# A change to a kernel

A Trainium2 kernel in raw Bass. Each change is traced through the code before it is run; then its result is given, and at the end why.

## The inputs

From the reference program:

~~~python
D_MODEL = 2048
BATCH = 1
SEQ = 512
DEPTH = 1
DEC_BATCH = 8
DEC_SEQ = 1
PAST_LEN = 256
PAGE_SIZE = 128
HEAD_DIM = 64
N_HEADS = 16
D_ATTN = N_HEADS * HEAD_DIM
D_CONV = D_MODEL - D_ATTN
CONV_W = 3
DIL_STEPS = 128
DILATIONS = (1, 4, 16)
WINDOWS = tuple(DIL_STEPS * d for d in DILATIONS)
W_MAX = max(WINDOWS)
N_BUCKETS = 32
MAX_EXACT = N_BUCKETS // 2
MAX_DIST = W_MAX
D_FF = ((8 * D_MODEL + 2) // 3 + 255) // 256 * 256
D_PLE = 256
EPS = 1e-6
SPLITS = [D_ATTN, 2 * D_ATTN, 3 * D_ATTN, 3 * D_ATTN + D_CONV, 3 * D_ATTN + 2 * D_CONV]
D_IN = 3 * D_ATTN + 3 * D_CONV
kernel_name = "hymba_dilated_swa_shortconv_step"
_drawn_inputs = setup_inputs
def setup_inputs(seed: int = 0) -> dict:
    key = jax.random.key(seed)
    ks = jax.random.split(key, 24)
    f32 = jnp.float32
    nrm = lambda k, shape, s=1.0: jax.random.normal(k, shape, f32) * s
    gain = lambda k, shape: 1.0 + 0.05 * jax.random.normal(k, shape, f32)
    L_buf = min(W_MAX, PAST_LEN)
    return {
        "x_prompt": nrm(ks[0], (BATCH, SEQ, D_MODEL)),
        "x_sample": nrm(ks[1], (DEC_BATCH, DEC_SEQ, D_MODEL)),
        "p_prompt": nrm(ks[2], (DEPTH, BATCH, SEQ, D_PLE)),
        "p_sample": nrm(ks[3], (DEPTH, DEC_BATCH, DEC_SEQ, D_PLE)),
        "cache_k": nrm(ks[4], (DEPTH, DEC_BATCH, L_buf, N_HEADS, HEAD_DIM)),
        "cache_v": nrm(ks[5], (DEPTH, DEC_BATCH, L_buf, N_HEADS, HEAD_DIM)),
        "state_conv": nrm(ks[6], (DEPTH, DEC_BATCH, CONV_W - 1, D_CONV)),
        "rel_bias": nrm(ks[7], (N_BUCKETS, N_HEADS), 0.5),
        "g_mix": gain(ks[8], (DEPTH, D_MODEL)),
        "w_in": nrm(ks[9], (DEPTH, D_MODEL, D_IN), D_MODEL ** -0.5),
        "q_norm": gain(ks[10], (DEPTH, HEAD_DIM)),
        "k_norm": gain(ks[11], (DEPTH, HEAD_DIM)),
        "conv_w": nrm(ks[12], (DEPTH, CONV_W, D_CONV), CONV_W ** -0.5),
        "g_attn_out": gain(ks[13], (DEPTH, D_ATTN)),
        "g_conv_out": gain(ks[14], (DEPTH, D_CONV)),
        "w_out": nrm(ks[15], (DEPTH, D_ATTN + D_CONV, D_MODEL), (D_ATTN + D_CONV) ** -0.5),
        "g_ffn": gain(ks[16], (DEPTH, D_MODEL)),
        "w_gate": nrm(ks[17], (DEPTH, D_MODEL, D_FF), D_MODEL ** -0.5),
        "w_up": nrm(ks[18], (DEPTH, D_MODEL, D_FF), D_MODEL ** -0.5),
        "w_down": nrm(ks[19], (DEPTH, D_FF, D_MODEL), D_FF ** -0.5),
        "g_ple": gain(ks[20], (DEPTH, D_MODEL)),
        "w_ple_gate": nrm(ks[21], (DEPTH, D_MODEL, D_MODEL), D_MODEL ** -0.5),
        "w_ple_proj": nrm(ks[22], (DEPTH, D_PLE, D_MODEL), D_PLE ** -0.5),
    }
def setup_inputs(seed=0):
    import zlib
    import numpy as np
    out = dict(_drawn_inputs(seed))
    spreads = {}
    factors = {'g_ple': 21.502}
    for name, (base, spread) in spreads.items():
        noise = np.random.default_rng([zlib.crc32(name.encode()), seed]).standard_normal(out[name].shape)
        drawn = base * np.exp(spread * noise) if base else spread * noise
        out[name] = __import__('jax').numpy.asarray(drawn.astype(out[name].dtype))
    for name, factor in factors.items():
        out[name] = (out[name] * factor).astype(out[name].dtype)
    return out
~~~

## The kernel

This version passes the check below. Parts that the changes do not touch are left out, as marked.

~~~python
from contextlib import ExitStack
import numpy as np
import concourse.bass as bass
from concourse import mybir
F32 = mybir.dt.float32
F32R = mybir.dt.float32r
ALU = mybir.AluOpType
ACT = mybir.ActivationFunctionType
X = mybir.AxisListType.X
P = 128
D_MODEL, SEQ, DEC, PAST = 2048, 512, 8, 256
HEADS, HD = 16, 64
D_ATTN = HEADS * HD
D_CONV = D_MODEL - D_ATTN
D_FF, D_PLE = 5632, 256
BUCKETS, MAX_EXACT, MAX_DIST = 32, 16, 2048
DIL_STEPS, DILATIONS = 128, (1, 4, 16)
EPS = 1e-6
MASKED = -1e30
T = SEQ + DEC
HALF = T // 2
KT = D_MODEL // P
KA = D_ATTN // P
KC = D_CONV // P
QB = SEQ // P
KU = 8
UNIT = KU * P
RAW, HILO = 2, 4
KP2 = KT // 2
EARLY = KP2 // 2
FT = D_FF // P
PAIRS = FT
TURN = 4
DOWN = ((4,), (7, 7), (8, 7), (6, 5))
CHUNKS = len(DOWN)
KCACHE = PAST // P
KP = D_PLE // P
BIAS_W = 640
ROW_W = PAST + 1
V_, K_, Q_, H_, C_, B_ = 2 * D_ATTN, D_ATTN, 0, 3 * D_ATTN, 3 * D_ATTN + 2 * D_CONV, 3 * D_ATTN + D_CONV
KINDS = (V_, K_, Q_, H_, C_, B_)
PAIR_UNITS = 2 * len(KINDS)
U_CONV = KA * PAIR_UNITS
U_ATTN = U_CONV + KT
U_G = U_ATTN + KT
G_UNITS = 7 * PAIRS
U_D = U_G + G_UNITS
U_CHUNK = [U_D + KT * sum(len(d) for d in DOWN[:c]) for c in range(CHUNKS)]
U_PLE = U_D + KT * sum(len(d) for d in DOWN)
F_CHUNK = [sum(sum(d) for d in DOWN[:c]) for c in range(CHUNKS + 1)]
PT = 4
U_GATE = U_PLE + KT // PT
T_CONV = KA * len(KINDS)
T_ATTN = T_CONV + KT
T_D = T_ATTN + KT
T_PLE = T_D + CHUNKS * KT
T_GATE = T_PLE + KT
ROWS = dict(mix=0, ffn=KT, ple=2 * KT, attn=3 * KT, conv=3 * KT + KA, taps=3 * KT + KA + KC)
ROWS["q"] = ROWS["taps"] + 3 * KC
ROWS["k"] = ROWS["q"] + 1
N_ROWS = ROWS["k"] + 1
SQ_X = KT
SQ_CONV = SQ_X + 2 * (KC + KA - 1)
SQ_ATTN = SQ_X + 2 * (KC + KA)
SQ_FFN = SQ_ATTN + 2 * KT
SQ_PLE = SQ_FFN + 2 * KT
N_X, N_CONV, N_ATTN, N_FFN, N_PLE = range(1, 6)
CONSTANTS = 13
PIECES = 8
XP = KT // PIECES
START_SPLITS = (2, 5, 9, 12)
X_OF = (0, 3, 1, 4, 5, 6, 2)
Z_, X_, Y_, W_ = (0, 0), (0, 1), (1, 0), (1, 1)
BANK_OF = (Z_, X_, Z_, Y_, W_, X_, Y_)
# ... lines 75 to 82 left out
    for x in range(BIAS_W):
        if count[x]:
            table[bucket[x], x] = 1.0
            table[BUCKETS, x] = np.log(float(count[x]))
        else:
            table[BUCKETS, x] = MASKED
    return table
class Span:
    def __init__(self, first, per=0, turn=0):
        assert first % HILO == 0 and per % HILO == 0
        self.first, self.per, self.turn = first, per, turn
    def count(self, u):
        return self.turn * self.per + (self.first + u + 1)
    def landed(self, u):
        first = self.first - G_UNITS if self.first >= U_D else self.first
        return self.turn * (16 * self.per // RAW) + 16 * ((first + u) // RAW + 1)
def build(nc, x_prompt, x_sample, p_prompt, p_sample, cache_k, cache_v, state_conv, rel_bias, g_mix,
          w_in, q_norm, k_norm, conv_w, g_attn_out, g_conv_out, w_out, g_ffn, w_gate, w_up, w_down,
          g_ple, w_ple_gate, w_ple_proj, table,
          y_prompt, y_sample, k_prompt, v_prompt, conv_prompt, k_sample, v_sample, conv_sample):
    w_in, w_out, w_gate, w_up, w_down = w_in[0], w_out[0], w_gate[0], w_up[0], w_down[0]
    w_ple_gate, w_ple_proj = w_ple_gate[0], w_ple_proj[0]
    xt_dram = nc.dram_tensor("xt_dram", (P, KT, T), F32, kind="Internal").ap()
    bias_dram = nc.dram_tensor("bias_dram", (HEADS, BIAS_W), F32, kind="Internal").ap()
    skew_dram = nc.dram_tensor("skew_dram", (HEADS, P, SEQ), F32, kind="Internal").ap()
    row_dram = nc.dram_tensor("row_dram", (KA, DEC, 2, ROW_W), F32, kind="Internal").ap()
    h_dram = nc.dram_tensor("h_dram", (P, KT, T), F32, kind="Internal").ap()
    f_dram = nc.dram_tensor("f_dram", (P, FT, 2, T), F32R, kind="Internal").ap()
    ctx = ExitStack()
    def sem(name):
        return ctx.enter_context(nc.semaphore(name))
    def sb(name, shape, dt=F32, scope=None):
        return (scope or ctx).enter_context(nc.sbuf_tensor(name, shape, dt))
    wraw = sb("wraw", [P, RAW, UNIT])
    whi = sb("whi", [P, HILO, UNIT], F32R)
    wlo = sb("wlo", [P, HILO, UNIT], F32R)
    cols = sb("cols", [P, N_ROWS])
    ident = sb("ident", [P, P])
    ones = sb("ones", [P, P])
    rstd = sb("rstd", [P, T])
    gsq = sb("gsq", [P, T])
    tmp = sb("tmp", [P, 4, T])
    headsum = sb("headsum", [P, P])
    half_mask = sb("half_mask", [P, 2])
    state_t = sb("state_t", [P, KC, 2 * DEC])
    row = tmp[0:2 * DEC, 3, 0:ROW_W]
    conv, gate_t, sq, qk_rstd = (tmp[:, n, :] for n in range(4))
    res, act_t, acc_h = tmp[:, 0:2, :], tmp[:, 2, :], tmp[:, 3, :]
    lower = ExitStack()
    slots_a = sb("slots_a", [P, KT // 2, 2, T], F32R, lower)
    hid = sb("hid", [P, KT, T], scope=lower)
    mixers = ExitStack()
    sums = sb("sums", [P, 2, T], scope=mixers)
    first_slots = ExitStack()
    slots_c = sb("slots_c", [P, KT // 2, 2, T], F32R, first_slots)
# ... lines 138 to 201 left out
    sig_t = sb("sig_t", [P, 2, T], scope=upper)
# ... lines 203 to 205 left out
    after = ExitStack()
# ... lines 207 to 214 left out
    def block_22(n):
        return blocks[:, 3 + n % 2, :]
    def mixed(t):
        return (slots_c if t < KT // 2 else slots_a)[:, t % (KT // 2), :, :]
    def f_slot(c, n):
        if c == 0:
            return slots_b[:, 15 + n, :, :]
        if c == 2:
            return slots_b[:, 4 + n, :, :]
        return slots_a[:, n, :, :] if n < 8 else slots_b[:, 19 + n - 8 if n < 10 else n - 10, :, :]
    def ple_slot(t):
        return slots_b[:, t + 1, :, :]
    def p_slot(t):
        return slots_b[:, 17 + t, :, :]
    def x_parts(p):
        return (xa_hi, xa_lo, p) if p < EARLY else (xb_hi, xb_lo, p - EARLY)
    acc = ctx.enter_context(nc.psum_tensor("acc", [P, 2, 2, 512], F32))
    aux = ctx.enter_context(nc.psum_tensor("aux", [P, 4, 512], F32))
    BANK_S, BANK_D, BANK_T, BANK_O = range(4)
    def halves(tile):
        return tile.rearrange("p (h t) -> p h t", h=2)
    def bank(at):
        return acc[:, at[0], at[1], 0:HALF]
    def pair_of(tile):
        return tile.rearrange("p n (h t) -> p n h t", h=2)
    def acc_of(slot):
        return acc[:, slot, :, 0:HALF]
# ... lines 242 to 244 left out
    s_wlo = sem("weights_split")
    s_unit = sem("unit_multiplied")
    s_read = sem("product_read")
# ... lines 248 to 277 left out
    s_h = sem("h_tile_summed")
    s_sig, s_f, s_fhi = sem("sigmoid"), sem("hidden_step"), sem("hidden_hi")
    d_h = [sem(f"h_stored{g}") for g in range(4)]
    d_fhi, d_flo = sem("hidden_hi_stored"), [sem(f"hidden_lo_stored{i}") for i in range(2)]
    l_f = [sem(f"hidden_landed{c}") for c in range(CHUNKS)]
# ... lines 283 to 285 left out
    s_sum, s_cp, s_ev, s_c11, s_sc = (sem("blocks_added"), sem("products_copied"), sem("products_combined"),
                                      sem("corner_combined"), sem("pair_scaled"))
# ... lines 288 to 292 left out
    FIRST = Span(0)
    block = ctx.enter_context(nc.Block())
    @block.sync
    def _(sp):
        def load(at, u, w, k0, nk, col, width=P):
            if not (at.first + u < RAW):
                sp.wait_ge(s_wlo, at.count(u) - RAW)
                sp.sem_inc(s_freed, 1)
            sp.dma_start(wraw[:, u % RAW, 0:nk * width].rearrange("p (k m) -> p k m", k=nk),
                         w[k0 * P:(k0 + nk) * P, bass.ds(col, width)].rearrange("(k p) m -> p k m", p=P)
                         ).then_inc(landed[u % RAW], 16)
        def pair(at, j):
            for n, kind in enumerate(KINDS):
                load(at, 2 * n, w_in, 0, KU, j * P + kind)
                load(at, 2 * n + 1, w_in, KU, KU, j * P + kind)
# ... lines 308 to 312 left out
        for part, m0 in enumerate((KT // 2, 0)):
# ... lines 314 to 321 left out
        def block(to, w, row, parity, col, landed_at):
            sp.dma_start(to.rearrange("q (p m) -> q p m", m=P),
                         w[:, bass.ds(col + row * P, P)].rearrange("(p j q) m -> j q p m", j=2, q=P)[parity]
                         ).then_inc(landed_at, 16)
        def block_pair(i, first=False, last=False):
            for e, w in enumerate((w_gate, w_up)):
                if not (first and e == 0):
                    sp.wait_ge(s_sum, i * 8 + 4 * e)
                    sp.sem_inc(s_freed, 1)
                block(block_11, w, 0, 0, i * (2 * P), l_11)
                block(block_21, w, 1, 0, i * (2 * P), l_21)
                if first and e == 0:
                    block(block_22(0), w, 1, 1, i * (2 * P), l_22[0])
                block(block_12, w, 0, 1, i * (2 * P), l_12)
                if last and e == 1:
                    continue
                if not (first and e == 0):
                    sp.wait_ge(s_wlo, i * 14 + (U_G + 7 * e - 7 + 5))
                    sp.sem_inc(s_freed, 1)
                if e == 0:
                    block(block_22(1), w_up, 1, 1, i * (2 * P), l_22[1])
                else:
                    block(block_22(0), w_gate, 1, 1, i * (2 * P) + 2 * P, l_22[0])
        sp.wait_ge(s_o, 2 * KA)
        sp.wait_ge(s_out, 4 * KA)
        block_pair(0, first=True)
        with sp.Fori(1, PAIRS // 2 - 1) as i:
            block_pair(i)
        block_pair(PAIRS // 2 - 1, last=True)
        for c, sizes in enumerate(DOWN):
            if len(sizes) == 1:
                with sp.Fori(0, KT // 4) as i:
                    at = Span(U_CHUNK[c], 4, i)
                    for b in range(4):
                        load(at, b, w_down, F_CHUNK[c], sizes[0], i * (4 * P) + b * P)
            else:
                with sp.Fori(0, KT // 2) as i:
                    at = Span(U_CHUNK[c], 4, i)
                    for b in range(2):
                        load(at, b, w_down, F_CHUNK[c], sizes[0], i * (2 * P) + b * P)
                    for b in range(2):
                        load(at, 2 + b, w_down, F_CHUNK[c] + sizes[0], sizes[1], i * (2 * P) + b * P)
        for i in range(KT // PT):
            load(Span(U_PLE), i, w_ple_proj, 0, KP, i * PT * P, PT * P)
        with sp.Fori(0, KT // 2) as i:
            at = Span(U_GATE, 4, i)
            for b in range(2):
                load(at, 2 * b, w_ple_gate, 0, KU, i * (2 * P) + b * P)
                load(at, 2 * b + 1, w_ple_gate, KU, KU, i * (2 * P) + b * P)
    @block.tensor
    def _(pe):
        mm = nc.tensor.matmul
        def unit(at, u, operand, tiles, slot, first, last, ready=None, between=None):
            pe.wait_ge(s_wlo, at.count(u))
            for n, kt in enumerate(tiles):
                if between:
                    between(n)
                if ready:
                    pe.wait_ge(ready[0], ready[1] + n)
                w_h = whi[:, u % HILO, n * P:(n + 1) * P]
                w_l = wlo[:, u % HILO, n * P:(n + 1) * P]
                x = operand(kt)
                begin, end = first and n == 0, last and n == len(tiles) - 1
                for h in range(2):
                    mm(acc[:, slot, h, 0:HALF], w_h, x[:, 0, h * HALF:(h + 1) * HALF], start=begin, stop=False)
                for h in range(2):
                    mm(acc[:, slot, h, 0:HALF], w_h, x[:, 1, h * HALF:(h + 1) * HALF], start=False, stop=False)
                for h in range(2):
                    done = mm(acc[:, slot, h, 0:HALF], w_l, x[:, 0, h * HALF:(h + 1) * HALF], start=False, stop=end)
            done.then_inc(s_unit, 1)
        def spread_sum(lhs, tile):
            for h in range(2):
                done = mm(aux[:, BANK_S + h, 0:HALF], lhs[:, :], tile[:, h * HALF:(h + 1) * HALF], start=True, stop=True)
            return done
        def products(out, hi, lo, rhi, rlo, begin, end):
            mm(out, hi, rhi, start=begin, stop=False)
            mm(out, hi, rlo, start=False, stop=False)
            return mm(out, lo, rhi, start=False, stop=end)
# ... lines 400 to 516 left out
        def transpose_x(t):
            if t % XP == 0:
                pe.wait_ge(l_x[t // XP], 16)
            if t >= 4:
                pe.wait_ge(s_xt, t - 3)
            for b in range(QB):
                done = nc.tensor.transpose(aux[:, t % 4, b * P:(b + 1) * P], x_nat[:, b, t * P:(t + 1) * P], ident[:, :])
            done.then_inc(s_tr0, 1)
        def transpose_later(n):
            transpose_x(KU + n)
# ... lines 527 to 553 left out
        at = Span(U_CONV)
# ... lines 555 to 575 left out
        def triples(w, u, pairs, ready=False):
            to = bank(BANK_OF[u])
            for p in pairs:
                if ready:
                    pe.wait_ge(s_xp, p + 1)
                hi, lo, n = x_parts(p)
                w_h = whi[:, w % HILO, p * P:(p + 1) * P]
                w_l = wlo[:, w % HILO, p * P:(p + 1) * P]
                mm(to, w_h, hi[:, n, X_OF[u], :], start=p == 0, stop=False)
                mm(to, w_h, lo[:, n, X_OF[u], :], start=False, stop=False)
                done = mm(to, w_l, hi[:, n, X_OF[u], :], start=False, stop=p == KP2 - 1)
            return done
        def gate_up(at, it, r, fresh=False):
            first = fresh and r == 0
            if first:
                for u in (0, 1, 3):
                    pe.wait_ge(s_wlo, at.count(u))
                    if u != 1:
                        pe.wait_ge(s_read, T_D - 1 + u // 3)
                    triples(u, u, range(EARLY), ready=True)
            for u in range(7):
                w = 7 * r + u
                pe.wait_ge(s_wlo, at.count(w))
                if not first:
                    if u == 0:
                        pe.wait_ge(s_cp, it * 8 + 2 * r)
                    if u == 1:
                        pe.wait_ge(s_ev, it * 24 + (6 * r - 2))
                    if u == 3:
                        pe.wait_ge(s_ev, it * 24 + 6 * r)
                if u == 2:
                    pe.wait_ge(s_cp, it * 8 + (2 * r + 1))
                if u == 5:
                    pe.wait_ge(s_ev, it * 24 + (6 * r + 1))
                if u == 6:
                    pe.wait_ge(s_ev, it * 24 + (6 * r + 2))
                begun = first and u in (0, 1, 3)
                done = triples(w, u, range(EARLY if begun else 0, KP2), ready=begun)
                done.then_inc(s_unit, 1)
                if first and u == 1:
                    pe.wait_ge(s_sqs, SQ_FFN)
# ... lines 617 to 622 left out
        def transpose_p():
            pe.wait_ge(l_p, 32)
            for t in range(KP):
                for q in range(QB):
                    nc.tensor.transpose(aux[:, BANK_T + t, q * P:(q + 1) * P], p_nat[:, q, t * P:(t + 1) * P],
                                        ident[:, :])
            for t in range(KP):
                done = nc.tensor.transpose(aux[:, BANK_S, t * DEC:(t + 1) * DEC],
                                           ps_nat[:, t * P:(t + 1) * P], ident[0:DEC, 0:DEC])
            done.then_inc(s_ptr, 1)
        def down_units(c, part):
            n0 = sum(DOWN[c][:part])
            return lambda n: f_slot(c, n), range(n0, n0 + DOWN[c][part])
        pe.wait_ge(l_f[0], 16 * DOWN[0][0])
        for b in range(4):
            if b < 2:
                pe.wait_ge(s_ev, 6 * PAIRS - 2 * (1 - b))
            if b == 0:
                pe.wait_ge(s_cp, 2 * PAIRS)
            else:
                pe.wait_ge(s_read, T_D + b - 1)
            unit(Span(U_D), b, *down_units(0, 0), b % 2, True, True)
        with pe.Fori(1, KT // 4) as i:
            for b in range(4):
                pe.wait_ge(s_read, i * 4 + (T_D + b - 1))
                unit(Span(U_D, 4, i), b, *down_units(0, 0), b % 2, True, True)
        for c in range(1, CHUNKS):
            pe.wait_ge(l_f[c], 16 * sum(DOWN[c]))
            if c == CHUNKS - 1:
                transpose_p()
            with pe.Fori(0, KT // 2) as i:
                at = Span(U_CHUNK[c], 4, i)
                for b in range(2):
                    pe.wait_ge(s_read, i * 2 + (T_D + c * KT + b - 1))
                    unit(at, b, *down_units(c, 0), b, True, False)
                for b in range(2):
                    unit(at, 2 + b, *down_units(c, 1), b, False, True)
        at = Span(U_PLE)
        for i in range(KT // PT):
            pe.wait_ge(s_wlo, at.count(i))
            for n in range(PT):
                m = i * PT + n
# ... lines 665 to 667 left out
                for kt in range(KP):
                    at_n = slice((kt * PT + n) * P, (kt * PT + n + 1) * P)
                    for h in range(2):
                        done = products(acc[:, m % 2, h, 0:HALF], whi[:, i % HILO, at_n], wlo[:, i % HILO, at_n],
                                        p_slot(kt)[:, 0, h * HALF:(h + 1) * HALF],
                                        p_slot(kt)[:, 1, h * HALF:(h + 1) * HALF],
                                        kt == 0, kt == KP - 1)
                done.then_inc(s_unit if n == PT - 1 else s_pm, 1)
        pe.wait_ge(s_x, 3 * KT)
        pe.wait_ge(s_sqs, SQ_PLE)
        spread_sum(ones, acc_h).then_inc(s_nsum, 1)
        def transpose_y(n):
            pe.wait_ge(s_y, n * 2)
            nc.tensor.transpose(aux[0:DEC, BANK_D, 0:P], y_t[:, SEQ:T], ident[:, :])
            for b in range(QB):
                done = nc.tensor.transpose(aux[:, BANK_S, b * P:(b + 1) * P], y_t[:, b * P:(b + 1) * P], ident[:, :])
            done.then_inc(s_ytr, 1)
# ... lines 685 to 703 left out
    def _(act):
        on = nc.scalar.activation
        def split(at, u, width=UNIT):
            act.wait_ge(landed[u % RAW], at.landed(u))
            if not (at.first + u < HILO):
                act.wait_ge(s_unit, at.count(u) - HILO)
            on(whi[:, u % HILO, 0:width], wraw[:, u % RAW, 0:width], ACT.Copy).then_inc(s_whi, 1)
        def root_of(tile, width):
            return on(halves(tile[:, :]), aux_sum, ACT.Sqrt, bias=EPS, scale=1.0 / width)
# ... lines 713 to 730 left out
        def q_hi(j):
            act.wait_ge(s_qk, 2 * j + 2)
            on(qhi[:, :], q_t[:, 0:SEQ], ACT.Copy).then_inc(s_qkhi, 1)
# ... lines 734 to 772 left out
        def pair(at, j, a, last=False):
# ... lines 774 to 786 left out
        def conv_hi(c):
            operand_hi(c, hid[:, KA + c, :], ROWS["conv"] + c).then_inc(s_xhi, 1)
        def operand_hi(m, source, gain):
            return on(mixed(m)[:, 0, :], source, ACT.Copy, scale=cols[:, gain:gain + 1])
# ... lines 791 to 800 left out
        def square_x(t):
            if t >= 4:
                act.wait_ge(s_sqs, t - 3)
            act.wait_ge(s_xt, t + 1)
            on(tmp[:, t % 4, :], hid[:, t, :], ACT.Square).then_inc(s_xsq, 1)
# ... lines 806 to 823 left out
        at = Span(U_CONV)
# ... lines 825 to 861 left out
        def half_scaled(p):
            act.wait_ge(s_h, KT + 2 * p + 2)
            if p >= 2:
                act.wait_ge(s_parts, 4 * (p - 1))
            g0 = ROWS["ffn"] + 2 * p
            on(b12[:, p % 2, :], hid[:, 2 * p, HALF:T], ACT.Copy, scale=cols[:, g0:g0 + 1]).then_inc(s_b12, 1)
        def parts_hi(p):
            hi, _, n = x_parts(p)
            g0 = ROWS["ffn"] + 2 * p
            on(hi[:, n, 0, :], hid[:, 2 * p, 0:HALF], ACT.Copy, scale=cols[:, g0:g0 + 1])
            on(hi[:, n, 1:3, :], halves(hid[:, 2 * p + 1, :]), ACT.Copy, scale=cols[:, g0 + 1:g0 + 2])
            act.wait_ge(s_parts, 4 * p + 4)
            on(hi[:, n, 3:6, :], parts[p % 2][:, 0:3, :], ACT.Copy)
            on(hi[:, n, 6, :], parts[p % 2][:, 3, :], ACT.Copy, scale=-1.0).then_inc(s_xphi, 1)
# ... lines 876 to 889 left out
        def gate_up(at, it, r, fresh=False, last=False):
# ... lines 891 to 928 left out
        def hidden_hi(i, source):
            act.wait_ge(s_f, i * 3 + 2)
            on(sig_t[:, :, :].bitcast(F32R), source, ACT.Copy).then_inc(s_fhi, 1)
# ... lines 932 to 940 left out
        def first_copy(i, b):
            m = i * 4 + b
            act.wait_ge(s_unit, m + (U_D + 1))
            on(halves(hid[:, m, :]), acc_of(b % 2), ACT.Copy).then_inc(s_read, 1)
# ... lines 945 to 973 left out
        def copy_y(n, slot):
            act.wait_ge(s_ytr, n)
            on(y_nat[:, slot, :, :], aux[:, BANK_S, :].rearrange("p (b f) -> p b f", b=QB), ACT.Copy).then_inc(s_ycp, 1)
            on(ys_nat[:, slot, :], aux[0:DEC, BANK_D, 0:P], ACT.Copy).then_inc(s_ycp, 1)
# ... lines 978 to 1003 left out
    def _(dve):
        V = nc.vector
        def split(at, u, width=UNIT):
            dve.wait_ge(s_whi, at.count(u))
            V.tensor_tensor(wlo[:, u % HILO, 0:width], wraw[:, u % RAW, 0:width],
                            whi[:, u % HILO, 0:width].bitcast(F32), ALU.subtract).then_inc(s_wlo, 1)
        def scaled(out, slot, by):
            return V.tensor_tensor(halves(out), acc_of(slot), halves(by[:, :]), ALU.mult)
        def operand_lo(m, source, gain):
            return V.scalar_tensor_tensor(mixed(m)[:, 1, :], source, cols[:, gain:gain + 1],
                                          mixed(m)[:, 0, :].bitcast(F32), ALU.mult, ALU.subtract)
# ... lines 1015 to 1089 left out
        def keys_times_q(e):
            part = kv.rearrange("p (b t) f -> p b t f", t=KCACHE)[:, 4 * e:4 * e + 4, :, :]
            return V.tensor_tensor(part, part, aux[:, BANK_D, :].rearrange("p (b f) -> p b f", b=4)
                                   .unsqueeze(2).broadcast_to([P, 4, KCACHE, P]), ALU.mult)
        def norm_q(j):
            norm_head(q_t, ROWS["q"], 2 * j + 1)
            V.tensor_copy(qkv_s[:, 0, :], q_t[:, SEQ:T]).then_inc(s_cols, 1)
            V.tensor_copy(qkv_s[:, 2, :], v_t[:, SEQ:T]).then_inc(s_cols, 1)
            dve.wait_ge(s_vhi, j + 1)
            V.tensor_tensor(vlo[:, :, :], v_nat[:, :, :], vhi[:, :, :].bitcast(F32), ALU.subtract).then_inc(s_v2, 1)
            dve.wait_ge(s_qkhi, 2 * j + 2)
            V.tensor_tensor(qlo[:, :], q_t[:, 0:SEQ], qhi[:, :].bitcast(F32), ALU.subtract).then_inc(s_qk2, 1)
# ... lines 1102 to 1144 left out
                def tap(t):
                    return cols[:, bass.ds(j + (ROWS["taps"] + t * KC), 1)]
# ... lines 1147 to 1167 left out
        def norm_head(tile, gain, n):
            dve.wait_ge(s_root, n + 1)
            V.reciprocal(qk_rstd[:, :], qk_rstd[:, :]).then_inc(s_inv, 1)
            dve.wait_ge(s_inv, n + 1)
            V.scalar_tensor_tensor(tile[:, :], tile[:, :], cols[:, gain:gain + 1], qk_rstd[:, :],
                                   ALU.mult, ALU.mult).then_inc(s_qk, 1)
            dve.wait_ge(s_qk, n + 1)
        def pair(at, j, a, last=False):
            for g in range(PAIR_UNITS):
                split(at, g + HILO)
                if a is not None:
                    attention(a, g)
                heads(j, a, g, last)
                if last and g == 10:
                    for c in range(KC - 1):
                        conv_lo(c)
        def conv_lo(c):
            dve.wait_ge(s_xhi, KT + c + 1)
            operand_lo(c, hid[:, KA + c, :], ROWS["conv"] + c).then_inc(s_x, 1)
# ... lines 1187 to 1209 left out
        at = Span(U_CONV)
# ... lines 1211 to 1235 left out
        def block_sum(at, it, r, n):
# ... lines 1237 to 1252 left out
            if n == 4:
                dve.wait_ge(s_wlo, at.count(7 * r + 3))
                out, a, b = sum_1, block_11, block_21
            V.tensor_tensor(out, a, b, ALU.add).then_inc(s_sum, 1)
        def block_lo(at, r, v):
            w = 7 * r + v
            source = (block_11, sum_2, block_12, sum_1, block_22(r), sum_1, sum_2)[v]
            dve.wait_ge(s_whi, at.count(w))
            V.tensor_tensor(wlo[:, w % HILO, :], source, whi[:, w % HILO, :].bitcast(F32), ALU.subtract
                            ).then_inc(s_wlo, 1)
        def blocks_ahead(at, it, r, v):
            if v == 0:
                block_sum(at, it, r, 1)
                block_sum(at, it, r, 2)
            if v == 2:
                block_sum(at, it, r, 3)
            if v == 4:
                block_sum(at, it, r, 4)
            block_lo(at, r, v)
        def parts_added(p):
            if p >= 2:
                dve.wait_ge(s_xp, p - 1)
            dve.wait_ge(s_b12, p + 1)
            dve.wait_ge(s_h, KT + 2 * p + 2)
            g0 = cols[:, ROWS["ffn"] + 2 * p:ROWS["ffn"] + 2 * p + 1]
            g1 = cols[:, ROWS["ffn"] + 2 * p + 1:ROWS["ffn"] + 2 * p + 2]
# ... lines 1279 to 1307 left out
        for m in range(KT):
            dve.wait_ge(s_unit, m + (U_ATTN + 1))
            dve.wait_ge(s_h, m + KT)
            scaled(act_t[:, :], m % 2, rstd_attn).then_inc(s_read, 1)
            dve.wait_ge(s_read, m + (T_ATTN + 1))
            V.tensor_tensor(hid[:, m, :], act_t[:, :], hid[:, m, :], ALU.add).then_inc(s_h, 1)
            if m + HILO < KT:
                split(Span(U_ATTN), m + HILO)
# ... lines 1316 to 1325 left out
        def hidden_last(i, gate_set):
            dve.wait_ge(s_sc, i * 2 + 2)
            dve.wait_ge(s_f, i * 3 + 1)
            V.tensor_tensor(gate_set, gate_set, up_t[:, :, :], ALU.mult).then_inc(s_f, 1)
        def hidden_lo(i, gate_set):
            dve.wait_ge(s_fhi, i + 1)
            V.tensor_tensor(gate_set.bitcast(F32R), gate_set, sig_t[:, :, :], ALU.subtract).then_inc(s_f, 1)
        def gate_up(at, it, r, fresh=False, last=False):
            i = it * 2 + r // 2
# ... lines 1335 to 1338 left out
            for u in range(7):
                w = 7 * r + u
                if u in (1, 3, 5, 6):
                    dve.wait_ge(s_unit, at.count(w))
                if u == 1:
                    dve.wait_ge(s_cp, it * 8 + (2 * r + 1))
                    if not first:
                        dve.wait_ge(s_ev, it * 24 + 6 * r)
                    V.tensor_tensor(v2_t, bank(X_), q1_t, ALU.subtract).then_inc(s_ev, 1)
                if u == 3:
                    dve.wait_ge(s_ev, it * 24 + (6 * r + 1))
                    V.tensor_tensor(v25_t, v2_t, bank(Y_), ALU.subtract).then_inc(s_ev, 1)
                if u == 5:
                    V.tensor_tensor(v3_t, bank(X_), v2_t, ALU.add).then_inc(s_ev, 1)
                    dve.wait_ge(s_cp, it * 8 + (2 * r + 2))
                    dve.wait_ge(s_ev, it * 24 + (6 * r + 2))
                    V.tensor_tensor(tile[:, 1, HALF:T], bank(X_), v25_t, ALU.add).then_inc(s_ev, 1)
                    dve.wait_ge(s_ev, it * 24 + (6 * r + 3))
                    V.tensor_tensor(tile[:, 1, 0:HALF], bank(W_), v3_t, ALU.add).then_inc(s_ev, 1)
                if u == 6:
                    V.tensor_tensor(tile[:, 0, HALF:T], bank(Y_), v25_t, ALU.subtract).then_inc(s_ev, 1)
                    if first:
                        dve.wait_ge(s_nroot, N_FFN)
                        V.reciprocal(rstd[:, :], rstd[:, :]).then_inc(s_ninv, 1)
                        dve.wait_ge(s_ninv, N_FFN)
                    dve.wait_ge(s_ev, it * 24 + (6 * r + 6))
                    dve.wait_ge(s_c11, it * 4 + (r + 1))
                    V.tensor_tensor(tile, tile, rstd[:, :].unsqueeze(1).broadcast_to([P, 2, T]), ALU.mult
# ... lines 1367 to 1375 left out
                if r % 2 == 1 and u == 1:
                    dve.wait_ge(s_sig, i + 1)
                    V.tensor_tensor(gate_set, gate_set, sig_t[:, :, :], ALU.mult).then_inc(s_f, 1)
                if r % 2 == 0 and u == 2 and not first:
                    hidden_lo(it * 2 + r // 2 - 1, set_before)
# ... lines 1381 to 1395 left out
        for c in range(1, CHUNKS):
# ... lines 1397 to 1403 left out
            with dve.Fori(0, KT // 2) as i:
# ... lines 1405 to 1407 left out
                for b in range(2):
                    m = i * 2 + b
                    dve.wait_ge(s_unit, at.count(2 + b))
                    if c == 2:
                        dve.wait_ge(s_h, m + (2 * KT + 1))
                    else:
                        dve.wait_ge(s_read, m + (T_D + (c - 1) * KT + 1))
                    V.tensor_tensor(halves(hid[:, m, :]), acc_of(b), halves(hid[:, m, :]), ALU.add).then_inc(s_read, 1)
                    split(at, HILO + 2 + b)
                    if c == 1:
                        dve.wait_ge(s_read, m + (T_D + KT + 1))
                        dve.wait_ge(l_res[b], i * 16 + (16 * (KT // 2) + 16))
                        V.tensor_tensor(hid[:, m, :], res[:, b, :], hid[:, m, :], ALU.add).then_inc(s_h, 1)
                    if c == CHUNKS - 1:
                        slot = slots_b[:, bass.ds(m + 1, 1), :, :].squeeze(1)
# ... lines 1423 to 1425 left out
        for u in range(KT // PT):
            for n in range(PT):
                if n == PT - 1:
                    dve.wait_ge(s_unit, U_PLE + u + 1)
                else:
                    dve.wait_ge(s_pm, u * (PT - 1) + n + 1)
# ... lines 1432 to 1437 left out
        def gate(i, first_turn=False, last_turn=False):
            at = Span(U_GATE, 4, i)
            for b in range(2):
                m = i * 2 + b
                if not last_turn:
                    split(at, HILO + 2 * b)
                dve.wait_ge(s_unit, at.count(2 * b + 1))
                scaled(res[:, 0, :], b, rstd).then_inc(s_read, 1)
                dve.wait_ge(s_sig, m + (PAIRS // 2 + 1))
                if not (first_turn and b == 0):
                    dve.wait_ge(s_y, m * 2)
# ... lines 1449 to 1460 left out
    def _(pool):
        G = nc.gpsimd
        def apart():
            pool.sem_inc(s_passed, 1)
        def add_squares(total, tile, before):
            pool.wait_ge(s_sqs, before)
            G.tensor_tensor(gsq[:, :], tile, tile, ALU.mult).then_inc(s_sqs, 1)
            pool.wait_ge(s_sqs, before + 1)
            G.tensor_tensor(total, total, gsq[:, :], ALU.add).then_inc(s_sqs, 1)
        def load_keys(a):
            pool.dma_start(kv[:, :, :], cache_k[0].rearrange("b (t p) h d -> p (b t) (h d)", p=P)[
                :, :, bass.ts(a, P)]).then_inc(l_kc, 16)
        def load_bias(a):
            pool.dma_start(row_bias[:, :], row_dram[a].rearrange("b e i -> (b e) i")).then_inc(l_row, 16)
        def load_skew(a):
            pool.dma_start(skew[:, :, :], skew_dram[bass.ds(a * 2, 2)].rearrange("e p y -> p e y")).then_inc(l_skew, 16)
        def load_values(a):
            pool.wait_ge(s_key, 4 * a + 2)
            apart()
            pool.dma_start(kv[:, :, :], cache_v[0].rearrange("b (t p) h d -> p (b t) (h d)", p=P)[
                :, :, bass.ts(a, P)]).then_inc(l_vc, 16)
        def attention(a):
            load_values(a)
# ... lines 1484 to 1517 left out
        def gains(name, count, source):
            first = ROWS[name] - KT
            pool.dma_start(gain_rows[first:first + count, :], source).then_inc(l_rows, 16)
# ... lines 1521 to 1532 left out
        for t in range(KT):
# ... lines 1534 to 1536 left out
            else:
                pool.wait_ge(s_const, CONSTANTS)
            G.tensor_tensor(acc_attn, acc_attn, tmp[:, t % 4, :], ALU.add).then_inc(s_sqs, 1)
        pool.wait_ge(s_cp0, 5)
        pool.dma_start(bias_dram, bias_sb[:, :]).then_inc(d_bias, 16)
        pool.wait_ge(d_bias, 16)
        def store_skew(first, last):
            shifted = bias_dram[first:last, P - 1:P - 1 + SEQ]
            shifted = bass.AP(tensor=shifted.tensor, offset=shifted.offset,
                              ap=[[BIAS_W, last - first], [-1, P], [1, SEQ]])
            pool.dma_start(skew_dram[first:last], shifted).then_inc(d_skew, 16)
# ... lines 1548 to 1560 left out
        for n in range(4):
            pool.wait_ge(s_unit, 4 + n)
            pool.dma_start(xt_dram[:, n * 4:(n + 1) * 4, :], hid[:, n * 4:(n + 1) * 4, :]).then_inc(d_spill, 16)
        for n in range(1, KA):
            pool.wait_ge(s_unit, 7 + min(n, 4))
            store_skew(2 * n, 2 * n + 2)
        pool.dma_start(conv_sample[0, :, 0, :], state_conv[0, :, 1, :]).then_inc(d_state, 16)
# ... lines 1568 to 1574 left out
            pool.wait_ge(s_conv, a + 2)
            add_squares(acc_conv, hid[:, a + (KA + 1), :], 4 * a + (SQ_X + 4))
        for i in range(KT):
            if i < 2:
                pool.wait_ge(s_conv, KC)
            else:
                pool.wait_ge(s_h, i - 1)
            pool.dma_start(res[:, i % 2, :], xt_dram[:, (KA + i) % KT, :]).then_inc(l_res[i % 2], 16)
            if i == 6:
                load_values(KA - 1)
            if i == 12:
                pool.wait_ge(s_o, 2 * KA)
                pool.wait_ge(s_out, 4 * KA)
                add_squares(acc_attn, hid[:, KA - 1, :], SQ_CONV)
        G.memset(acc_h, 0.0).then_inc(s_zero, 1)
        pool.wait_ge(s_zero, 2)
        pool.wait_ge(d_v, 16 * KA)
        pool.wait_ge(d_k, 16 * KA)
        pool.wait_ge(d_small, 64 * KA)
        for m in range(KT):
            pool.wait_ge(s_h, m + (KT + 1))
            if m % 4 == 3:
                pool.dma_start(h_dram[:, m - 3:m + 1, :], hid[:, m - 3:m + 1, :]).then_inc(d_h[m // 4], 16)
            add_squares(acc_h, hid[:, m, :], m * 2 + SQ_ATTN)
        def store_hidden(i, s):
            pool.wait_ge(s_f, i * 3 + 3)
            apart()
            pool.dma_start(f_dram[:, bass.ds(i * 2, 2), 0, :], sig_t[:, :, :].bitcast(F32R)).then_inc(d_fhi, 16)
            pool.dma_start(f_dram[:, bass.ds(i * 2, 2), 1, :], tmp[:, 2 * s:2 * s + 2, :].bitcast(F32R)
                           ).then_inc(d_flo[s], 16)
        def load_hidden(c, n):
            pool.dma_start(f_slot(c, n), f_dram[:, F_CHUNK[c] + n, :, :]).then_inc(l_f[c], 16)
        def load_residual(m):
            pool.dma_start(res[:, m % 2, :], h_dram[:, m, :]).then_inc(l_res[m % 2], 16)
        def corner(it, r):
            tile = tmp[:, r // 2 * 2, 0:HALF] if r % 2 == 0 else up_t[:, 0, 0:HALF]
            pool.wait_ge(s_cp, it * 8 + (2 * r + 2))
            G.tensor_tensor(tile, tile, q1_t, ALU.add).then_inc(s_c11, 1)
        def corners(it, fresh=False):
            for r in range(TURN):
                corner(it, r)
                if r % 2 == 0 and not (fresh and r == 0):
                    store_hidden(it * 2 + (r // 2 - 1), (r // 2 + 1) % 2)
        corners(0, fresh=True)
        with pool.Fori(1, PAIRS // TURN) as it:
            corners(it)
        for g in range(4):
            pool.wait_ge(d_h[g], 16)
        pool.wait_ge(s_wlo, U_D)
        pool.wait_ge(s_sum, 4 * PAIRS)
        pool.wait_ge(d_fhi, 16 * 2)
        pool.wait_ge(d_flo[0], 16)
        pool.wait_ge(d_flo[1], 16)
        for n in range(DOWN[0][0]):
            load_hidden(0, n)
        store_hidden(PAIRS // 2 - 1, 1)
        pool.wait_ge(s_unit, U_D)
        pool.wait_ge(s_ev, 6 * PAIRS)
        pool.wait_ge(d_fhi, 16 * (PAIRS // 2))
        pool.wait_ge(d_flo[0], 16 * (PAIRS // 4))
        pool.wait_ge(d_flo[1], 16 * (PAIRS // 4))
        for n in range(sum(DOWN[1])):
            if n >= 2:
                pool.wait_ge(s_unit, U_D + n - 1)
            load_hidden(1, n)
        load_residual(0)
        load_residual(1)
        pool.wait_ge(s_unit, U_CHUNK[1])
        for m in range(KT - 1):
            load_hidden(2, m)
            if m + 2 < KT:
                pool.wait_ge(s_h, 2 * KT + m + 1)
                load_residual(m + 2)
        pool.wait_ge(s_h, 3 * KT)
        pool.dma_start(p_nat[:, :, :], p_prompt[0, 0].rearrange("(b p) f -> p b f", p=P)).then_inc(l_p, 16)
        pool.dma_start(ps_nat[:, :], p_sample[0, :, 0, :]).then_inc(l_p, 16)
        G.memset(acc_h, 0.0).then_inc(s_zero, 1)
        pool.wait_ge(s_read, T_D + 2 * KT)
        for n in range(sum(DOWN[3])):
            load_hidden(3, n)
        pool.wait_ge(s_zero, 3)
        with pool.Fori(0, KT) as m:
            pool.wait_ge(s_read, m + (T_PLE - KT + 1))
            add_squares(acc_h, hid[:, m, :], m * 2 + SQ_FFN)
        with pool.Fori(0, KT // 2) as i:
            for b in range(2):
                m = i * 2 + b
                pool.wait_ge(s_ycp, i * 4 + (2 * b + 2))
                apart()
                pool.dma_start(y_prompt[0].rearrange("(b p) f -> p b f", p=P)[:, :, bass.ts(m, P)],
                               y_nat[:, b, :, :]).then_inc(d_y[b], 16)
                pool.dma_start(y_sample[:, 0, bass.ts(m, P)], ys_nat[:, b, :]).then_inc(d_y[b], 16)
        for b in range(2):
            pool.wait_ge(d_y[b], KT // 2 * 32)
        pool.wait_ge(d_state, 16)
        pool.wait_ge(d_spill, 64)
    ctx.close()
def kernel(**inputs):
    import concourse.bacc as bacc
    from concourse.bass_utils import run_bass_kernel_spmd as run
    nc = bacc.Bacc("TRN2", target_bir_lowering=False, num_devices=1)
    names = ("x_prompt", "x_sample", "p_prompt", "p_sample", "cache_k", "cache_v", "state_conv", "rel_bias",
             "g_mix", "w_in", "q_norm", "k_norm", "conv_w", "g_attn_out", "g_conv_out", "w_out", "g_ffn",
             "w_gate", "w_up", "w_down", "g_ple", "w_ple_gate", "w_ple_proj")
    arrays = {f"in_{n}": np.ascontiguousarray(inputs[n]) for n in names}
    arrays["in_table"] = bucket_table()
    args = [nc.dram_tensor(n, a.shape, mybir.dt.from_np(a.dtype), kind="ExternalInput").ap()
# ... lines 1682 to 1685 left out
    args += [nc.dram_tensor(f"out_{n}", s, F32, kind="ExternalOutput").ap() for n, s in outs.items()]
# ... lines 1687 to 1690 left out
~~~

## The check

Each version is built for the chip and then run in the instruction-level simulator with its race detector on. The run must end, and the outputs must be finite and agree with the reference within bounds. A version can fail by a data race, a semaphore race, a deadlock, NaN or inf, wrong values, a read of memory that it has not written, or a refusal by the build. The simulator fills memory that was never written with NaN and refuses most reads of bytes that still belong to an earlier tile.

## Change 1, to the kernel above

~~~diff
--- before.py
+++ after.py
@@ -107,7 +107,7 @@
     skew_dram = nc.dram_tensor("skew_dram", (HEADS, P, SEQ), F32, kind="Internal").ap()
     row_dram = nc.dram_tensor("row_dram", (KA, DEC, 2, ROW_W), F32, kind="Internal").ap()
     h_dram = nc.dram_tensor("h_dram", (P, KT, T), F32, kind="Internal").ap()
-    f_dram = nc.dram_tensor("f_dram", (P, FT, 2, T), F32R, kind="Internal").ap()
+    f_dram = nc.dram_tensor("f_dram", (P, FT, 2, T), F32, kind="Internal").ap()
     ctx = ExitStack()
     def sem(name):
         return ctx.enter_context(nc.semaphore(name))
@@ -348,19 +348,37 @@
         with sp.Fori(1, PAIRS // 2 - 1) as i:
             block_pair(i)
         block_pair(PAIRS // 2 - 1, last=True)
-        for c, sizes in enumerate(DOWN):
-            if len(sizes) == 1:
-                with sp.Fori(0, KT // 4) as i:
-                    at = Span(U_CHUNK[c], 4, i)
-                    for b in range(4):
-                        load(at, b, w_down, F_CHUNK[c], sizes[0], i * (4 * P) + b * P)
-            else:
-                with sp.Fori(0, KT // 2) as i:
-                    at = Span(U_CHUNK[c], 4, i)
-                    for b in range(2):
-                        load(at, b, w_down, F_CHUNK[c], sizes[0], i * (2 * P) + b * P)
-                    for b in range(2):
-                        load(at, 2 + b, w_down, F_CHUNK[c] + sizes[0], sizes[1], i * (2 * P) + b * P)
+        def load_hidden(c, n):
+            sp.dma_start(f_slot(c, n).bitcast(F32), f_dram[:, F_CHUNK[c] + n, :, :]).then_inc(l_f[c], 16)
+        sp.wait_ge(s_wlo, U_D)
+        sp.wait_ge(s_sum, 4 * PAIRS)
+        sp.wait_ge(d_fhi, 16 * 2)
+        sp.wait_ge(d_flo[0], 16)
+        sp.wait_ge(d_flo[1], 16)
+        for u in range(2):
+            load(Span(U_D), u, w_down, 0, DOWN[0][0], u * P)
+        for n in range(DOWN[0][0]):
+            load_hidden(0, n)
+        for m in range(2, KT):
+            load(Span(U_D), m, w_down, 0, DOWN[0][0], m * P)
+            if m == 4:
+                sp.wait_ge(s_unit, U_D)
+                sp.wait_ge(s_ev, 6 * PAIRS)
+                sp.wait_ge(d_flo[0], 16 * 5)
+                sp.wait_ge(d_flo[1], 16 * 4)
+            for n in {4: (0, 1), 5: (2, 3)}.get(m, (m - 2,) if m > 5 else ()):
+                if n == 7:
+                    sp.wait_ge(d_fhi, 16 * (PAIRS // 2))
+                load_hidden(1, n)
+        for c in range(1, CHUNKS):
+            after = sum(DOWN[c + 1]) if c + 1 < CHUNKS else 0
+            for i in range(KT // 2):
+                at = Span(U_CHUNK[c] + 4 * i)
+                for b in range(4):
+                    part = b // 2
+                    load(at, b, w_down, F_CHUNK[c] + part * DOWN[c][0], DOWN[c][part], (2 * i + b % 2) * P)
+                    if b % 2 == 1 and 2 * i + part - 1 in range(after):
+                        load_hidden(c + 1, 2 * i + part - 1)
         for i in range(KT // PT):
             load(Span(U_PLE), i, w_ple_proj, 0, KP, i * PT * P, PT * P)
         with sp.Fori(0, KT // 2) as i:
@@ -1599,11 +1617,9 @@
         def store_hidden(i, s):
             pool.wait_ge(s_f, i * 3 + 3)
             apart()
-            pool.dma_start(f_dram[:, bass.ds(i * 2, 2), 0, :], sig_t[:, :, :].bitcast(F32R)).then_inc(d_fhi, 16)
-            pool.dma_start(f_dram[:, bass.ds(i * 2, 2), 1, :], tmp[:, 2 * s:2 * s + 2, :].bitcast(F32R)
+            pool.dma_start(f_dram[:, bass.ds(i * 2, 2), 0, :], sig_t[:, :, :]).then_inc(d_fhi, 16)
+            pool.dma_start(f_dram[:, bass.ds(i * 2, 2), 1, :], tmp[:, 2 * s:2 * s + 2, :]
                            ).then_inc(d_flo[s], 16)
-        def load_hidden(c, n):
-            pool.dma_start(f_slot(c, n), f_dram[:, F_CHUNK[c] + n, :, :]).then_inc(l_f[c], 16)
         def load_residual(m):
             pool.dma_start(res[:, m % 2, :], h_dram[:, m, :]).then_inc(l_res[m % 2], 16)
         def corner(it, r):
@@ -1620,38 +1636,18 @@
             corners(it)
         for g in range(4):
             pool.wait_ge(d_h[g], 16)
-        pool.wait_ge(s_wlo, U_D)
-        pool.wait_ge(s_sum, 4 * PAIRS)
-        pool.wait_ge(d_fhi, 16 * 2)
-        pool.wait_ge(d_flo[0], 16)
-        pool.wait_ge(d_flo[1], 16)
-        for n in range(DOWN[0][0]):
-            load_hidden(0, n)
         store_hidden(PAIRS // 2 - 1, 1)
-        pool.wait_ge(s_unit, U_D)
-        pool.wait_ge(s_ev, 6 * PAIRS)
-        pool.wait_ge(d_fhi, 16 * (PAIRS // 2))
         pool.wait_ge(d_flo[0], 16 * (PAIRS // 4))
-        pool.wait_ge(d_flo[1], 16 * (PAIRS // 4))
-        for n in range(sum(DOWN[1])):
-            if n >= 2:
-                pool.wait_ge(s_unit, U_D + n - 1)
-            load_hidden(1, n)
         load_residual(0)
         load_residual(1)
-        pool.wait_ge(s_unit, U_CHUNK[1])
-        for m in range(KT - 1):
-            load_hidden(2, m)
-            if m + 2 < KT:
-                pool.wait_ge(s_h, 2 * KT + m + 1)
-                load_residual(m + 2)
+        for m in range(2, KT):
+            pool.wait_ge(s_h, 2 * KT + m - 1)
+            load_residual(m)
         pool.wait_ge(s_h, 3 * KT)
+        pool.wait_ge(d_flo[1], 16 * (PAIRS // 4))
         pool.dma_start(p_nat[:, :, :], p_prompt[0, 0].rearrange("(b p) f -> p b f", p=P)).then_inc(l_p, 16)
         pool.dma_start(ps_nat[:, :], p_sample[0, :, 0, :]).then_inc(l_p, 16)
         G.memset(acc_h, 0.0).then_inc(s_zero, 1)
-        pool.wait_ge(s_read, T_D + 2 * KT)
-        for n in range(sum(DOWN[3])):
-            load_hidden(3, n)
         pool.wait_ge(s_zero, 3)
         with pool.Fori(0, KT) as m:
             pool.wait_ge(s_read, m + (T_PLE - KT + 1))
~~~

### Trace

1. The hunks, in order.
   - `f_dram` changes dtype from F32R to F32; its shape stays (128, 44, 2, 520).
   - The sync queue gains `load_hidden`, which writes `f_slot(c, n).bitcast(F32)` from `f_dram` and increments `l_f[c]`. It also gains waits on `s_wlo`, `s_sum`, `d_fhi`, `d_flo`, `s_unit` and `s_ev`. The down-projection loops become static and interleave weights with hidden tiles.
   - `store_hidden` loses its F32R bitcasts, and `load_hidden` leaves the pool.
   - The pool tail loses the hidden loads and their waits. It keeps `d_h`, `d_fhi` only by way of the stores, and `d_flo[0]` at 176. The wait for `d_flo[1]` at 176 moves after `s_h` 3*KT, and `load_residual` is regrouped.

2. Dtypes. Both sides of the load are F32, and both sides of each store are F32. The Trainium skill says a float32r destination always makes a DMA cast, and casts are SWDGE only. With the bitcast the sync queue carries a plain copy. The bytes are the same 4-byte words, already produced through F32R outputs in `hidden_hi` and `hidden_lo`. Nothing printed shows a builder rule against the view.

3. Unit numbers. U_CONV = 96, U_ATTN = 112, U_G = 128, G_UNITS = 308, U_D = 436. U_CHUNK = 436, 452, 484, 516. All are multiples of 4, so `u % RAW` with relative u names the same slot as before. `Span(U_CHUNK[c] + 4 * i).count(b)` is 452 + 4i + b + 1 for c = 1, equal to the old turn form. For chunk 0, `Span(U_D)` with m = 0..15 uses slots 0..3 in turn and waits `s_wlo` ≥ 433 + m, as before. Each load still increments `s_freed` once and its `landed` slot by 16. Counts close.

4. Does the new `sp.wait_ge(s_wlo, U_D)` before load 436 deadlock? Splits run two units ahead: unit 435 is split at u = 4 of the last product, before the splits of 436 and 437. Units up to 435 need block loads issued earlier. All 4*44 = 176 block sums precede the last block splits. Two stores are finished long before. No cycle.

5. Is the m = 4 wait safe? `s_unit` ≥ 436 and `s_ev` ≥ 264 need only units whose weights are issued. `d_flo` ≥ 80 and 64 are nine earlier stores. At m = 9, `d_fhi` ≥ 352 needs store 21, which the pool issues after `s_f` 66 and `d_h`. Those depend on no later sync load: weights 0..8 of chunk 0 are issued and hidden tiles 0..3 too. The printed part shows no cycle.

6. Contents of chunk 1: tiles 4..17, pairs i = 2..8. Stores alternate: even i on `d_flo[0]`, odd on `d_flo[1]`. Five even (0..8) and four odd (1..7) match 80 and 64. For high halves with n < 7, only 32 is waited explicitly. `sig_t` is reused by each pair, and `s_ev` 264 follows DVE's `s_sig` ≥ 22, so the previous high stores must have been released before the sigmoid of pair 21. That ACT wait lies in omitted `gate_up` lines; the reuse requires it.

7. Slot reuse. Chunk 1 uses slots_a[0..7], slots_b 19, 20, 0..3; chunk 0 uses slots_b 15..18. They are disjoint, so the removed `s_unit` ≥ U_D + n - 1 is only pacing. Chunk 2 uses slots_b 4..18; slot 15 is n = 11, loaded at i = 6, when `s_wlo` ≥ 474 was met and `s_unit` ≥ 472 follows. Chunk 0 ended at 452. Closed.

8. Chunk 3 goes into chunk 1's slots. n = 0 comes at chunk 2, i = 0, b = 3, after `s_wlo` ≥ 484. Split of unit 483 waited for `s_unit` ≥ 482, so units 482 and 483 may still run. These are part 1 units reading n = 7..13, while slots_a[0] belongs to part 0, finished at 482. n = 7 comes at i = 4. Closed. Trip ends: n = 14 at i = 7, b = 3 in chunk 1, and n = 10 at i = 5, b = 3 in chunk 2, so every tile is loaded once.

9. Contents of chunk 3: F_CHUNK[3] = 4 + 14 + 15 = 33, so tiles 33..43, pairs 16..21. Who orders the stores before these loads?
   - High half: `sp.wait_ge(d_fhi, 16 * (PAIRS // 2))` = 352 covers all 22.
   - Low half, even: pool waits `d_flo[0]` 176 before `load_residual(0)`. DVE waits `l_res` in chunk 1, and its `s_read` leads through PE to `s_unit`, ACT and `s_wlo` to sync. Pair 20 is covered.
   - Low half, odd: pairs up to 19 are covered by reuse of tmp 2:4 before pair 21. Pair 21 itself is stored by `store_hidden(PAIRS // 2 - 1, 1)` into `f_dram[:, 42:44, 1, :]` with `d_flo[1]` reaching 176.

10. Does anything carry `d_flo[1]` ≥ 176 to sync? Sync's own wait is 16 * 4 = 64. The sole printed wait for 176 is on the pool, after `s_h` ≥ 3*KT. What follows it is the p loads and the memset. `l_p` is consumed by `transpose_p` at c = 3, and `s_zero` by the pool itself. Yet n = 9 (tile 42) is issued in chunk 2 at i = 5, b = 1, before c = 3 on PE. The c = 2 DVE adds wait on `s_unit` and `s_h` only, both independent of that pool wait. So the low-half store of tiles 42 and 43 and the sync loads of n = 9 and 10 have no printed order. Formerly `pool.wait_ge(d_flo[1], 16 * (PAIRS // 4))` stood before all those loads.

11. Could queue order help? The residual loads follow the store on the pool queue and their completion is observed. The Trainium skill states that two DMAs through the same engine are not ordered in writes and that the completion semaphore is the ordering to use. `d_fhi` covers the separate high-half DMA only.

12. A second place: `h_dram` stores read `hid`, with completion on `d_h[g]`. The pool waited for these before `load_hidden(0, n)`, so `l_f[0]` gated PE and then `first_copy`, which overwrites `hid[:, m, :]`. Now sync waits for no `d_h`, and the pool's waits precede only store 21. `first_copy(0)` waits only `s_unit` ≥ 437. Printed lines leave store-read against ACT-write unordered. ACT lines 932 to 940 are left out and might wait, so this is less firm by itself.

13. tmp after the move. `res` is tmp 0:2, protected by `d_flo[0]` 176. `acc_h` is tmp 3, protected by the moved `d_flo[1]` wait before the memset. The p loads keep `s_h` 3*KT. These close.

14. Weighing. Arithmetic, slots and progress hold. The `hid` overwrite would be met first, if no omitted line waits for `d_h`; the `f_dram` low-half read of tiles 42 and 43 follows. In time the data probably lands early, so values would likely be right, but the detector needs an order. The forecast is a data race, with the remaining doubt on omitted waits.

Verdict before the run: it fails with a data race (chance of passing: 30 in 100).

### Result

The version passed the check.

## Why change 1 passed

A near version deadlocked:

~~~text
DeadlockException: Deadlock detected!
simulate(): machine quiescent with 6 timeline(s) still parked — deadlock:
  Core 0: ACT waits for SP, SP waits for PL, PL waits for DVE, DVE waits for ACT.
  The program has branches, so an instruction said to be still to come may never run.
  Core 0: ACT is stuck at I-8060 (EventSemaphore, just before kernel.py:726): unit_landed1 (Sem101) is 1040 and must be >= 1056. SP I-450 (DMACopy, kernel.py:301) would add 16, but comes 3 instructions after I-446, where SP is stuck; 58 more instructions would add to it.
[cut]
~~~

From that version to this one:

~~~diff
--- before.py
+++ after.py
@@ -362,11 +362,13 @@
         for m in range(2, KT):
             load(Span(U_D), m, w_down, 0, DOWN[0][0], m * P)
-            if m == 2:
+            if m == 4:
                 sp.wait_ge(s_unit, U_D)
                 sp.wait_ge(s_ev, 6 * PAIRS)
-                sp.wait_ge(d_fhi, 16 * (PAIRS // 2))
-                sp.wait_ge(d_flo[0], 16 * (PAIRS // 4))
-                sp.wait_ge(d_flo[1], 16 * (PAIRS // 4))
-            load_hidden(1, m - 2)
+                sp.wait_ge(d_flo[0], 16 * 5)
+                sp.wait_ge(d_flo[1], 16 * 4)
+            for n in {4: (0, 1), 5: (2, 3)}.get(m, (m - 2,) if m > 5 else ()):
+                if n == 7:
+                    sp.wait_ge(d_fhi, 16 * (PAIRS // 2))
+                load_hidden(1, n)
         for c in range(1, CHUNKS):
             after = sum(DOWN[c + 1]) if c + 1 < CHUNKS else 0
~~~

The place most easily broken is progress while the last gate/up product is finishing. `RAW, HILO = 2, 4`, so splits run four units ahead. ACT must split unit 439 (m = 3), which needs `landed[1]` at 16 * (131 // 2 + 1) = 1056, before the last pair is finished.

The near version stopped sync at `if m == 2:`, before load m = 3, with waits including `d_fhi` ≥ 352. That total needs store 21, and so `s_f` ≥ 66. The message shows this ring: ACT stuck at 1040 of 1056, SP at I-446 three instructions before the DMA I-450, then PL, DVE and ACT. Likely the `d_fhi` wait held SP. The passing version issues loads 2, 3 and 4 first, waits there for `s_unit` ≥ 436, `s_ev` ≥ 264 and, of the stores, only the nine low-half ones (80 and 64), and leaves `d_fhi` 352 to n = 7.

The low half of tiles 42 and 43 has an indirect order. Store 21 precedes `load_residual(0)` and `load_residual(1)` on the Pool queue. The Trainium skill says all 16 engines post an SWDGE completion, as strongly ordered writes landing after each engine's earlier writes. DVE's `l_res` wait at c = 1 then reaches sync through `s_wlo`, before n = 9. The pass is consistent with this; that the detector uses this rule is likely, not shown.

On a chip. No chip run of this version is shown, and a pass in the simulator leaves that open.

The trace in hindsight. The forecast was wrong. Steps 10 and 11 failed: `d_flo[1]` ≥ 176 was treated as the only possible order. Step 11 cited the rule that data writes of two DMAs are unordered, but omitted the strongly ordered semaphore write. The printed `load_residual` and `dve.wait_ge(l_res[b], ...)` complete that chain.

Step 12 missed the same rule: the `h_dram` stores precede the hidden stores on Pool, and sync's `d_fhi` and `d_flo` waits gate `l_f[0]`, hence PE and `first_copy`. No race was reported there, so the passing version shows neither alleged fault.

Step 3 misread `RAW` as 4. Slots alternate 0 and 1, and the wait is `s_wlo` ≥ 435 + m. Step 4's "two units ahead" should be four. In step 7, n = 11 follows `s_wlo` ≥ 476; in step 8, n = 0 follows `s_wlo` ≥ 486, still giving `s_unit` ≥ 482. Step 5 placed the waits correctly but never tested the split of unit 439, the tight case.

To carry over. When loads and waits move between queues, check that every weight needed by the split-ahead distance is issued before a wait on the stage's last result. Before calling a removed DMA wait a race, check whether a later awaited SWDGE completion on the same queue covers the earlier write.
